# Gated linear attention plus biased attention layer with gated convolutional feed-forward

A Trainium2 kernel in Tile, and a series of changes to it. Each change is traced through the code, then its result is given.

The kernel keeps most activations transposed with features on partitions, and splits most fp32 matmul operands into a rounded F32R part and a remainder, so `mm3` forms a product from three matmuls. Most weights arrive through `jobs`: `stream` loads two jobs ahead on the sync queue into tag `wr` and splits them into tags `wh` and `wl`, each tag of three slots, runs a job's matmuls into tiles of tag `bank` (8 PSUM banks), evacuates them, and then runs the steps attached to the job. Those steps carry the chunked recurrent attention (`decay`, `keys`, `gla_a`, `gla_b`) and the softmax attention (`att_a`, `att_b`, `att_c`), whose bias is spread through the DRAM tile `fd`. Working tiles share tag `u` with `N_U` = 75 slots, and constants live in single-slot tiles of `cst`. Waits between engines and DMAs come from the tracked reads and writes of each tile, and a slot is passed on once every access to its earlier tile is done.

## The inputs

The reference program's inputs, by name, type and shape:

~~~text
x: float32 [1, 512, 1024]
rel_bias: float32 [32, 8]
norm_mix: float32 [1, 1024]
w_in: float32 [1, 1024, 6672]
w_lr_up: float32 [1, 16, 512]
b_forget: float32 [1, 512]
gla_out_norm: float32 [1, 1024]
w_branch_gla: float32 [1, 1024, 1024]
w_branch_moba: float32 [1, 512, 1024]
w_out: float32 [1, 1024, 1024]
norm_ffn: float32 [1, 1024]
w_up: float32 [1, 1024, 5632]
conv_w: float32 [1, 3, 5632]
conv_b: float32 [1, 5632]
w_down: float32 [1, 2816, 1024]
norm_final: float32 [1024]
~~~

## The kernel

This version passes the check below.

~~~python
import math
from contextlib import ExitStack
import concourse.bass as bass
import concourse.masks as masks
import concourse.mybir as mybir
F32 = mybir.dt.float32
F32R = mybir.dt.float32r
BF16 = mybir.dt.bfloat16
I32 = mybir.dt.int32
ACT = mybir.ActivationFunctionType
OP = mybir.AluOpType
P = 128
T = 512
NT = T // P
D = 1024
KD = D // P
GH, DK, DV, RANK = 4, 128, 256, 16
TAU = 16.0
MH, DH = 8, 64
FF = 2816
NF = FF // P
EPS = 1e-6
NEG = -1e30
BUCKETS, MAXDIST = 32, 128
C_QA, C_KA, C_VA, C_RA, C_LR = 0, 512, 1024, 2048, 3072
C_QB, C_KB, C_VB, C_G = 3088, 3600, 4112, 4624
V_GMIX, V_BF, V_GON, V_GFFN, V_CB, V_CW = 0, 8, 12, 20, 28, 72
V_N = V_CW + 3 * 2 * NF
N_U, N_WR, N_WS = 75, 3, 3
AHEAD, N_IDLE, LAST, GLA_STEP = 2, 9, 3, 2
def hybrid_layer(tc, xT, vecs, rel_bias, onehot, w_qa, w_t, w_lr, w_va, w_vb, w_lr_up,
                 w_gla, w_moba, w_out, w_up, w_down, g_fin, out):
    nc = tc.nc
    with ExitStack() as ctx:
        pool = lambda *a, **k: ctx.enter_context(tc.tile_pool(*a, **k))
        cst = pool(name="cst", bufs=1)
        wp = pool(name="wp", bufs=1)
        up = pool(name="up", bufs=1)
        sp = pool(name="sp", bufs=1)
        ps = pool(name="ps", bufs=1, space=bass.MemoryType.PSUM)
        dr = pool(name="dr", bufs=1, space=bass.MemoryType.DRAM)
        def U(name, dt=F32):
            return up.tile([P, T], dt, name=name, tag="u", bufs=N_U)
        def bank(name):
            return ps.tile([P, T], F32, name=name, tag="bank", bufs=8)
        def small(name, n=4):
            return sp.tile([P, n], F32, name=name, tag=f"small{n}", bufs=16)
        def split(hi, lo, src):
            nc.scalar.activation(hi, src, ACT.Copy)
            nc.vector.tensor_tensor(lo, src, hi.bitcast(F32), OP.subtract)
        def pair(name, src):
            h, l = U(f"{name}_h", F32R), U(f"{name}_l", F32R)
            split(h, l, src)
            return h, l
        def mm3(o, a, b, start, stop):
            (ah, al), (bh, bl) = a, b
            nc.tensor.matmul(o, ah, bh, start=start, stop=False)
            nc.tensor.matmul(o, ah, bl, start=False, stop=False)
            nc.tensor.matmul(o, al, bh, start=False, stop=stop)
        def cut(t, sl):
            return t[0][:, sl], t[1][:, sl]
        jobs = []
        def job(name, src, run, after=None):
            jobs.append([name, src, run, after or []])
        def load(j):
            name, src = jobs[j][:2]
            raw = wp.tile([P, 1024], F32, name=f"{name}_r", tag="wr", bufs=N_WR)
            hi = wp.tile([P, 1024], F32R, name=f"{name}_h", tag="wh", bufs=N_WS)
            lo = wp.tile([P, 1024], F32R, name=f"{name}_l", tag="wl", bufs=N_WS)
            nc.sync.dma_start(raw, src)
            split(hi, lo, raw)
            jobs[j][1] = (hi, lo)
        loaded = 0
        def ahead(n):
            nonlocal loaded
            while loaded < min(n, len(jobs)):
                load(loaded)
                loaded += 1
        def stream():
            for n in range(len(jobs)):
                ahead(n + 1 + AHEAD)
                jobs[n][2](jobs[n][1])
                for step in jobs[n][3]:
                    step()
        zero = cst.tile([P, T], BF16, name="zero")
        nc.vector.memset(zero, 0.0)
        idle = bank("idle")
        for _ in range(N_IDLE):
            nc.tensor.matmul(idle, zero[:, 0:P], zero, start=True, stop=True)
        warm = small("warm")
        nc.scalar.activation(warm, zero[:, 0:NT], ACT.Exp)
        vec = cst.tile([P, V_N], F32, name="vec")
        xraw, wq, hT = [], [], []
        nc.sync.dma_start(vec[:, 0:V_CB], vecs[:, 0:V_CB])
        for k in range(KD):
            xr, wr = U(f"xr{k}"), U(f"wqr{k}")
            nc.sync.dma_start(xr, xT[k])
            nc.sync.dma_start(wr, w_qa[k])
            xraw.append(xr)
            wq.append(wr)
        lr_raw = cst.tile([P, KD, RANK], F32, name="lr_raw")
        nc.sync.dma_start(lr_raw, w_lr)
        wlu = cst.tile([2 * RANK, GH * DK], F32, name="wlu")
        nc.sync.dma_start(wlu, w_lr_up)
        wqs = []
        for k in range(KD):
            g = vec[:, V_GMIX + k : V_GMIX + k + 1]
            h, l = U(f"hh{k}", F32R), U(f"hl{k}", F32R)
            wh, wl = U(f"wqh{k}", F32R), U(f"wql{k}", F32R)
            nc.scalar.activation(h, xraw[k], ACT.Copy, scale=g)
            nc.vector.scalar_tensor_tensor(l, xraw[k], g, h.bitcast(F32), OP.mult, OP.subtract)
            split(wh, wl, wq[k])
            hT.append((h, l))
            wqs.append((wh, wl))
        ident = cst.tile([P, P], F32, name="ident")
        masks.make_identity(nc, ident)
        ones = cst.tile([P, 1], F32, name="ones")
        nc.gpsimd.memset(ones, 1.0)
        mhalf = cst.tile([P, NT], F32, name="mhalf")
        nc.gpsimd.memset(mhalf, -0.5)
        chain = cst.tile([P, T], F32, name="chain")
        nc.gpsimd.memset(chain, 1.0)
        nc.gpsimd.memset(chain[:, 0:T:P], 0.0)
        causal = cst.tile([P, GH, P], F32, name="causal")
        nc.gpsimd.memset(causal, 1.0)
        nc.gpsimd.affine_select(causal, causal, pattern=[[0, GH], [1, P]], compare_op=OP.is_ge, fill=0.0, base=0,
                                channel_multiplier=-1)
        def rsqrt(name, ss, n, n_cols):
            r = small(name, n_cols)
            nc.vector.tensor_scalar(r, ss, 1.0 / n, EPS, OP.mult, OP.add)
            nc.gpsimd.tensor_tensor(r, r, mhalf[:, :n_cols], OP.pow)
            return r
        def rms_col(name, sq):
            st = bank(f"{name}_st")
            for i in range(NT):
                nc.tensor.matmul(st[:, i : i + 1], sq[:, bass.ts(i, P)], ones, start=True, stop=True)
            return rsqrt(f"{name}_c", st[:, 0:NT], D, NT)
        def rms_row(name, col, row):
            b = bank(f"{name}_b")
            for i in range(NT):
                nc.tensor.matmul(b[:, bass.ts(i, P)], col[:, i : i + 1].broadcast_to([P, P]), ident,
                                 start=True, stop=True)
            nc.vector.tensor_copy(row, b)
        sq = None
        for k in range(KD):
            s = U(f"sq{k}")
            nc.gpsimd.tensor_tensor(s, xraw[k], xraw[k], OP.mult)
            if k == 0:
                sq = s
            else:
                nc.gpsimd.tensor_tensor(sq, sq, s, OP.add)
        qa_ps = [bank(f"qa{m}") for m in range(GH)]
        for k in range(KD):
            for m in range(GH):
                mm3(qa_ps[m], cut(wqs[k], bass.ts(m, P)), hT[k], k == 0, k == KD - 1)
        lr = cst.tile([P, KD, 2 * RANK], F32R, name="lr")
        nc.scalar.activation(lr[:, :, 0:RANK], lr_raw, ACT.Copy)
        nc.vector.tensor_tensor(lr[:, :, RANK:], lr_raw, lr[:, :, 0:RANK].bitcast(F32), OP.subtract)
        lr_ps = bank("lr_ps")
        for k in range(KD):
            nc.tensor.matmul(lr_ps[: 2 * RANK, :], lr[:, k, :], hT[k][0], start=k == 0, stop=False)
            nc.tensor.matmul(lr_ps[: 2 * RANK, :], lr[:, k, :], hT[k][1], start=False, stop=k == KD - 1)
        rrow = cst.tile([P, T], F32, name="rrow")
        rcol = rms_col("n1", sq)
        alr = U("alr")
        qa = {}
        def norm_row():
            rms_row("n1", rcol, rrow)
            nc.vector.tensor_tensor(alr[: 2 * RANK, :], lr_ps[: 2 * RANK, :], rrow[: 2 * RANK, :], OP.mult)
            for m in range(GH):
                qa[m] = U(f"qaT{m}")
                nc.vector.scalar_tensor_tensor(qa[m], qa_ps[m], DK ** -0.5, rrow, OP.mult, OP.mult)
        FW = 3 * P
        fd = dr.tile([MH, P, FW], F32, name="fd")
        def bias_spread():
            nc.gpsimd.dma_start(vec[:, V_CB:], vecs[:, V_CB:])
            rb = cst.tile([BUCKETS, MH], F32, name="rb")
            nc.gpsimd.dma_start(rb, rel_bias)
            oh = U("oh")
            nc.gpsimd.dma_start(oh[:BUCKETS, : 2 * P], onehot)
            bias_ps = bank("bias_ps")
            nc.tensor.matmul(bias_ps[:MH, : 2 * P], rb, oh[:BUCKETS, : 2 * P], start=True, stop=True)
            fb = cst.tile([MH, FW], F32, name="fb")
            nc.gpsimd.memset(fb, NEG)
            nc.vector.tensor_copy(fb[:, 0 : 2 * P], bias_ps[:MH, 0 : 2 * P])
            nc.gpsimd.dma_start(fd[:, 0, :], fb)
            for h in range(MH):
                nc.gpsimd.dma_start(fd[h, 1:, :], fd[h, 0:1, :].broadcast_to([P - 1, FW]))
        def t_job(name, src, tiles, nk, evac, after=None):
            def run(w):
                o = bank(name)
                for k in range(nk):
                    mm3(o, cut(w, bass.ts(k, P)), tiles[k], k == 0, k == nk - 1)
                evac(o)
            job(name, src, run, after)
        def n_jobs(name, w_src, evac, afters=None):
            n = KD // 2
            os_ = []
            for j in range(n):
                def run(w, j=j):
                    if j == 0:
                        os_.extend(bank(f"{name}{i}") for i in range(NT))
                    for s in range(2):
                        k = 2 * j + s
                        for i in range(NT):
                            mm3(os_[i], cut(hT[k], bass.ts(i, P)), cut(w, bass.ts(s, T)), k == 0, k == KD - 1)
                    if j == n - 1:
                        for i in range(NT):
                            evac(i, os_[i])
                job(f"{name}{j}", w_src[j], run, (afters or {}).get(j))
        qt, kt, qd, ke, dec, ex = {}, {}, {}, {}, {}, {}
        v3 = lambda t: t.rearrange("p (c i) -> p c i", c=NT)
        def decay(h):
            z = bank(f"z{h}")
            nc.tensor.matmul(z, wlu[:, bass.ts(h, P)], alr[: 2 * RANK, :], start=True, stop=True)
            bf = vec[:, V_BF + h : V_BF + h + 1]
            e, m, b = U(f"e{h}"), U(f"m{h}"), U(f"b{h}")
            nc.scalar.activation(e, z, ACT.Abs, bias=bf)
            nc.vector.tensor_scalar(m, z, bf, 0.0, OP.add, OP.min)
            nc.scalar.activation(e, e, ACT.Exp, scale=-1.0)
            nc.scalar.activation(e, e, ACT.Ln, bias=1.0)
            nc.vector.tensor_tensor(m, m, e, OP.subtract)
            nc.vector.tensor_tensor_scan(b, chain, m, 0.0, OP.mult, OP.add)
            b3 = v3(b)
            d1, d2 = U(f"d1{h}"), U(f"d2{h}")
            nc.vector.tensor_tensor(v3(d1), b3, b3[:, :, P // 2 - 1 : P // 2].broadcast_to([P, NT, P]), OP.subtract)
            nc.vector.tensor_tensor(v3(d2), b3[:, :, P - 1 : P].broadcast_to([P, NT, P]), b3, OP.subtract)
            eb, eq = U(f"eb{h}"), U(f"eq{h}")
            nc.scalar.activation(eb, b, ACT.Exp, scale=1.0 / TAU)
            nc.scalar.activation(eq, d1, ACT.Exp, scale=1.0 / TAU)
            nc.scalar.activation(d1, d1, ACT.Exp, scale=-1.0 / TAU)
            nc.scalar.activation(d2, d2, ACT.Exp, scale=1.0 / TAU)
            dc = small(f"dec{h}")
            nc.vector.tensor_copy(dc, eb[:, P - 1 : T : P])
            dec[h] = dc
            nc.vector.tensor_tensor(eq, eq, qa[h], OP.mult)
            nc.vector.tensor_tensor(eb, eb, qa[h], OP.mult)
            qt[h] = eq
            qd[h] = pair(f"qd{h}", eb)
            ex[h] = d1, d2
        kas = {}
        def ka_evac(h):
            def f(o):
                if h == 0:
                    norm_row()
                kas[h] = U(f"kaT{h}")
                nc.vector.tensor_tensor(kas[h], o, rrow, OP.mult)
            return f
        def keys(h):
            d1, d2 = ex[h]
            nc.vector.tensor_tensor(d1, d1, kas[h], OP.mult)
            nc.vector.tensor_tensor(d2, d2, kas[h], OP.mult)
            kt[h], ke[h] = d1, d2
        va = {}
        def va_evac(half):
            def f(i, o):
                h, l = U(f"vah{half}{i}", F32R), U(f"val{half}{i}", F32R)
                r = rcol[:, i : i + 1]
                nc.scalar.activation(h, o, ACT.Copy, scale=r)
                nc.vector.scalar_tensor_tensor(l, o, r, h.bitcast(F32), OP.mult, OP.subtract)
                va[half, i] = (h, l)
            return f
        S = {}
        o_n, at, kes = {}, {}, {}
        def gla_a(c):
            tc_ = bass.ts(c, P)
            a_ps = bank(f"a_ps{c}")
            for h in range(GH):
                nc.tensor.matmul(a_ps[:, bass.ts(h, P)], kt[h][:, tc_], qt[h][:, tc_], start=True, stop=True)
            a = U(f"a{c}")
            nc.gpsimd.memset(a, 0.0)
            nc.vector.copy_predicated(a, causal.rearrange("p h i -> p (h i)").bitcast(I32), a_ps)
            at[c] = pair(f"at{c}", a)
            if c < NT - 1:
                ke_ps = bank(f"ke_ps{c}")
                for h in range(GH):
                    nc.tensor.transpose(ke_ps[:, bass.ts(h, P)], ke[h][:, tc_], ident)
                kes[c] = pair(f"ke{c}", ke_ps)
        def gla_b(c):
            tc_ = bass.ts(c, P)
            val = lambda h: cut(va[h // 2, c], bass.ts(h % 2, DV))
            if c < NT - 1:
                s_ps = [bank(f"s_ps{c}{i}") for i in range(2)]
                for h in range(GH):
                    mm3(s_ps[h // 2][:, bass.ts(h % 2, DV)], cut(kes[c], bass.ts(h, P)), val(h), True, True)
                for i in range(2):
                    s = U(f"s{c}{i}")
                    if c == 0:
                        nc.vector.tensor_copy(s, s_ps[i])
                    else:
                        for hh in range(2):
                            w_ = bass.ts(hh, DV)
                            nc.vector.scalar_tensor_tensor(s[:, w_], S[c, i][0][:, w_], dec[2 * i + hh][:, c : c + 1],
                                                           s_ps[i][:, w_], OP.mult, OP.add)
                    S[c + 1, i] = (s, pair(f"s{c}{i}", s))
            o_ps = [bank(f"o_ps{c}{i}") for i in range(2)]
            for h in range(GH):
                o = o_ps[h // 2][:, bass.ts(h % 2, DV)]
                mm3(o, cut(at[c], bass.ts(h, P)), val(h), True, c == 0)
                if c > 0:
                    mm3(o, cut(qd[h], tc_), cut(S[c, h // 2][1], bass.ts(h % 2, DV)), False, True)
            ss = small(f"ss{c}")
            for h in range(GH):
                junk = sp.tile([P, DV], F32, name=f"junk{c}{h}", tag="junk", bufs=2)
                nc.scalar.activation(junk, o_ps[h // 2][:, bass.ts(h % 2, DV)], ACT.Square, accum_out=ss[:, h : h + 1])
            r = rsqrt(f"ro{c}", ss, DV, GH)
            for i in range(2):
                n_ = U(f"on{c}{i}")
                for hh in range(2):
                    nc.vector.tensor_scalar(n_[:, bass.ts(hh, DV)], o_ps[i][:, bass.ts(hh, DV)],
                                            r[:, 2 * i + hh : 2 * i + hh + 1], None, OP.mult)
                o_n[c, i] = n_
        def rows(o, n, scale, name):
            t = U(name)
            for half in range(2):
                nc.vector.scalar_tensor_tensor(t[bass.ts(half, DH), :], o[bass.ts(n, DH), :], scale,
                                               rrow[bass.ts(n, DH), :], OP.mult, OP.mult)
            return t
        qs, ks, vb = {}, {}, {}
        def qb_evac(p):
            def f(o):
                for n in range(2):
                    d = rows(o, n, DH ** -0.5, f"qb2{p}{n}")
                    q = U(f"qs{p}{n}", F32R)
                    nc.scalar.activation(q, d, ACT.Copy)
                    nc.vector.tensor_tensor(q[DH:, :], d[DH:, :], q[DH:, :].bitcast(F32), OP.subtract)
                    qs[2 * p + n] = q
            return f
        def kb_evac(p):
            def f(o):
                for n in range(2):
                    ks[2 * p + n] = pair(f"kb{p}{n}", rows(o, n, 1.0, f"kb2{p}{n}"))
            return f
        def vb_evac(i, o):
            r = rcol[:, i : i + 1]
            for g in range(2):
                t = U(f"vb{g}{i}", F32R)
                t4 = t.rearrange("p (h s d) -> p h s d", h=4, s=2)
                o3 = o[:, bass.ts(g, 4 * DH)].rearrange("p (h d) -> p h d", h=4)
                nc.scalar.activation(t4[:, :, 0, :], o3, ACT.Copy, scale=r)
                nc.vector.scalar_tensor_tensor(t4[:, :, 1, :], o3, r, t4[:, :, 0, :].bitcast(F32), OP.mult, OP.subtract)
                vb[g, i] = t
        lg, pt, ob, biases = {}, {}, {}, {}
        def bias_load(h):
            bias = U(f"bias{h}")
            nc.gpsimd.dma_start(bias[:, 2 * P :], bass.AP(tensor=fd.tensor, offset=fd.offset + h * P * FW + P - 1,
                                                          ap=[[FW - 1, P], [1, 2 * P]]))
            nc.gpsimd.tensor_copy(bias[:, : 2 * P], bias[:, 2 * P : 2 * P + 1].broadcast_to([P, 2 * P]))
            biases[h] = bias
        def att_a(h):
            mx, sm = small(f"mx{h}"), small(f"sm{h}")
            b3, b20, b1 = bank(f"l3_{h}"), bank(f"l20_{h}"), bank(f"l1_{h}")
            rows_ = {}
            for i, l_ps in ((3, b3), (2, b20[:, P:]), (0, b20[:, :P]), (1, b1)):
                w_ = P * (i + 1)
                q = qs[h][:, bass.ts(i, P)]
                nc.tensor.matmul(l_ps[:, :w_], q, ks[h][0][:, :w_], start=True, stop=False)
                nc.tensor.matmul(l_ps[:, :w_], q, ks[h][1][:, :w_], start=False, stop=True)
                l = U(f"lg{h}{i}")
                nc.vector.tensor_tensor_reduce(l[:, :w_], l_ps[:, :w_], biases[h][:, T - w_:], 1.0, -3e38,
                                               OP.add, OP.max, mx[:, i : i + 1])
                rows_[i] = l
            nc.vector.tensor_scalar(mx, mx, -1.0, None, OP.mult)
            for i in range(NT):
                w_ = P * (i + 1)
                nc.scalar.activation(rows_[i][:, :w_], rows_[i][:, :w_], ACT.Exp, bias=mx[:, i : i + 1],
                                     accum_out=sm[:, i : i + 1])
            nc.vector.reciprocal(sm, sm)
            for i in range(NT):
                w_ = P * (i + 1)
                nc.vector.tensor_scalar(rows_[i][:, :w_], rows_[i][:, :w_], sm[:, i : i + 1], None, OP.mult)
            lg[h] = rows_
        def att_b(h):
            pt[h] = []
            for j in range(NT):
                w_ = T - P * j
                p_ps = bank(f"p_ps{h}{j}")
                for i in range(j, NT):
                    nc.tensor.transpose(p_ps[:, bass.ts(i - j, P)], lg[h][i][:, bass.ts(j, P)], ident)
                ph, pl = U(f"ph{h}{j}", F32R), U(f"pl{h}{j}", F32R)
                split(ph[:, :w_], pl[:, :w_], p_ps[:, :w_])
                pt[h].append((ph[:, :w_], pl[:, :w_]))
        def att_c(h):
            if h % 2 == 0:
                ob[h // 2] = U(f"obh{h // 2}", F32R), U(f"obl{h // 2}", F32R)
            o = bank(f"ob_ps{h}")
            for j in range(NT):
                v = vb[h // 4, j][:, bass.ts(h % 4, P)]
                for s in range(2):
                    nc.tensor.matmul(o[:, P * j :], v, pt[h][j][s], start=j == 0 and s == 0, stop=j == NT - 1 and s == 1)
            lo = U(f"obx{h}")
            sl = bass.ts(h % 2, DH)
            oh_, ol_ = ob[h // 2]
            nc.scalar.activation(lo[sl, :], o[DH:, :], ACT.Copy)
            nc.vector.tensor_tensor(lo[sl, :], o[:DH, :], lo[sl, :], OP.add)
            split(oh_[sl, :], ol_[sl, :], lo[sl, :])
        ras, gts, oa = {}, {}, {}
        def row_evac(d, m, name):
            def f(o):
                d[m] = U(f"{name}{m}")
                nc.vector.tensor_tensor(d[m], o, rrow, OP.mult)
            return f
        def oa_fin(m):
            s = U(f"sg{m}")
            nc.scalar.activation(s, ras[m], ACT.Sigmoid)
            nc.vector.scalar_tensor_tensor(s, ras[m], vec[:, V_GON + m : V_GON + m + 1], s, OP.mult, OP.mult)
            t_ps = bank(f"oaT{m}")
            w_ = bass.ts(m % 4, P)
            for c in range(NT):
                nc.tensor.transpose(t_ps[:, bass.ts(c, P)], o_n[c, m // 4][:, w_], ident)
            nc.vector.tensor_tensor(s, t_ps, s, OP.mult)
            oa[m] = pair(f"oa{m}", s)
        mix, h2T, x2T, x2 = {}, {}, {}, {}
        NM = MH * DH // P
        def bb_job(mm, after=None):
            def run(w):
                for s in range(2):
                    m = 2 * mm + s
                    o = bank(f"bb{m}")
                    for k in range(NM):
                        mm3(o, cut(w, bass.ts(s * NM + k, P)), ob[k], k == 0, k == NM - 1)
                    g = gts[KD + m]
                    nc.scalar.activation(g, g, ACT.Sigmoid)
                    nc.vector.tensor_tensor(g, o, g, OP.mult)
            job(f"bb{mm}", w_moba[mm], run, after)
        def ba_evac(m):
            def f(o):
                g = gts[m]
                nc.scalar.activation(g, g, ACT.Sigmoid)
                nc.vector.tensor_tensor(g, o, g, OP.mult)
                nc.vector.tensor_tensor(g, g, gts[KD + m], OP.add)
                mix[m] = pair(f"mix{m}", g)
            return f
        sq2 = {}
        def x_load(m):
            x2T[m] = U(f"x2T{m}")
            nc.sync.dma_start(x2T[m], xT[m])
        def out_evac(m):
            def f(o):
                t = x2T[m]
                nc.vector.tensor_tensor(t, o, t, OP.add)
                g = vec[:, V_GFFN + m : V_GFFN + m + 1]
                h, l = U(f"h2h{m}", F32R), U(f"h2l{m}", F32R)
                nc.scalar.activation(h, t, ACT.Copy, scale=g)
                nc.vector.scalar_tensor_tensor(l, t, g, h.bitcast(F32), OP.mult, OP.subtract)
                h2T[m] = (h, l)
                s = U(f"sq2{m}")
                nc.scalar.activation(s, t, ACT.Square)
                if m == 0:
                    sq2[0] = s
                else:
                    nc.gpsimd.tensor_tensor(sq2[0], sq2[0], s, OP.add)
            return f
        row2 = cst.tile([P, T], F32, name="row2")
        def x2_back(i, half):
            t_ps = bank(f"x2_ps{i}{half}")
            for q in range(4):
                nc.tensor.transpose(t_ps[:, bass.ts(q, P)], x2T[4 * half + q][:, bass.ts(i, P)], ident)
            x2[i, half] = U(f"x2{i}{half}")
            nc.scalar.activation(x2[i, half], t_ps, ACT.Copy)
        ys, gT, first = {}, {}, {}
        def up_evac(f, half):
            def run(o):
                if f == 0 and half == 0:
                    first["col"] = rms_col("n2", sq2[0])
                    first["o"] = o
                    return
                if f == 0:
                    rms_row("n2", first["col"], row2)
                    up_tile(f, 0, first["o"])
                up_tile(f, half, o)
            return run
        def up_tile(f, half, o):
            e = half * NF + f
            y, u = U(f"y{half}_{f}"), U(f"u{half}_{f}")
            w_ = lambda j: vec[:, V_CW + 3 * e + j : V_CW + 3 * e + j + 1]
            nc.vector.tensor_tensor(u, o, row2, OP.mult)
            nc.scalar.activation(y, u, ACT.Identity, scale=w_(2), bias=vec[:, V_CB + e : V_CB + e + 1])
            nc.vector.scalar_tensor_tensor(y[:, 1:], u[:, : T - 1], w_(1), y[:, 1:], OP.mult, OP.add)
            nc.vector.scalar_tensor_tensor(y[:, 2:], u[:, : T - 2], w_(0), y[:, 2:], OP.mult, OP.add)
            ys[half] = y
            if half:
                a, b = ys[0], ys[1]
                nc.scalar.activation(a, a, ACT.Silu)
                nc.vector.tensor_tensor(a, a, b, OP.mult)
                gT[f] = pair(f"g{f}", a)
        fo, wd = {}, {}
        gf = []
        def down_mm(f, i, half):
            mm3(fo[i, half], cut(gT[f], bass.ts(i, P)), cut(wd[f], bass.ts(half, T)), f == 0, f == NF - 1)
        def down_job(f):
            def run(w):
                if f == 0:
                    fo.update({(i, half): bank(f"fo{i}{half}") for i in range(NT) for half in range(2)})
                    for half in range(2):
                        t = U(f"gf{half}")
                        nc.sync.dma_start(t, g_fin[bass.ts(half, T)].partition_broadcast(P))
                        gf.append(t)
                wd[f] = w
                if f < NF - LAST:
                    for i in range(NT):
                        for half in range(2):
                            down_mm(f, i, half)
                if f == NF - 1:
                    for i in range(NT):
                        final(i)
            job(f"wd{f}", w_down[f], run)
        def final(i):
            s3 = small(f"s3{i}")
            for half in range(2):
                for f in range(NF - LAST, NF):
                    down_mm(f, i, half)
                r = x2[i, half]
                nc.vector.tensor_tensor(r, fo[i, half], r, OP.add)
                j_ = U(f"jf{i}{half}")
                nc.scalar.activation(j_, r, ACT.Square, accum_out=s3[:, half : half + 1])
            nc.vector.tensor_tensor(s3[:, 2:3], s3[:, 0:1], s3[:, 1:2], OP.add)
            r3 = rsqrt(f"r3{i}", s3[:, 2:3], D, 1)
            for half in range(2):
                r = x2[i, half]
                nc.vector.scalar_tensor_tensor(r, r, r3, gf[half], OP.mult, OP.mult)
                nc.sync.dma_start(out[bass.ts(i, P), bass.ts(half, T)], r)
        do = lambda f, *a: (lambda: f(*a))
        for h in range(GH):
            t_job(f"ka{h}", w_t[h], hT, KD, ka_evac(h), [do(decay, h), do(keys, h)])
        for half in range(2):
            n_jobs(f"va{half}", w_va[half], va_evac(half))
        gla = [[] for _ in range(12)]
        for c in range(NT):
            gla[GLA_STEP * c].append(do(gla_a, c))
            gla[GLA_STEP * c + 1].append(do(gla_b, c))
        gla[3].append(bias_spread)
        gla[9].append(do(bias_load, 0))
        gla[10].append(do(bias_load, 1))
        for p in range(MH // 2):
            t_job(f"qb{p}", w_t[4 + p], hT, KD, qb_evac(p), gla[2 * p])
            t_job(f"kb{p}", w_t[8 + p], hT, KD, kb_evac(p), gla[2 * p + 1])
        n_jobs("vb", w_vb, vb_evac, {j: gla[8 + j] for j in range(NT)})
        slots = [[] for _ in range(3 * KD + 4)]
        for h in range(MH):
            a = (h * 5) // 2
            slots[a].append(do(att_a, h))
            slots[a + 2].append(do(att_b, h))
            slots[a + 3].append(do(att_c, h))
            if h + 2 < MH:
                slots[a].append(do(bias_load, h + 2))
        for m in range(KD):
            slots[20 + m // 2].append(do(oa_fin, m))
        for m in range(KD):
            t_job(f"ra{m}", w_t[12 + m], hT, KD, row_evac(ras, m, "ra"), slots[m])
        for m in range(2 * KD):
            t_job(f"g{m}", w_t[20 + m], hT, KD, row_evac(gts, m, "gt"), slots[KD + m])
        for mm in range(KD // 2):
            bb_job(mm, [])
        for m in range(KD):
            t_job(f"ba{m}", w_gla[m], oa, KD, ba_evac(m), [do(x_load, m)])
        for m in range(KD):
            t_job(f"xo{m}", w_out[m], mix, KD, out_evac(m))
        for f in range(NF):
            t_job(f"ua{f}", w_up[f], h2T, KD, up_evac(f, 0), [do(x2_back, f // 2, f % 2)] if f < 2 * NT else None)
            t_job(f"ub{f}", w_up[NF + f], h2T, KD, up_evac(f, 1))
        for f in range(NF):
            down_job(f)
        stream()
def _onehot():
    import numpy as np
    d = np.arange(2 * P - 1, -1, -1)
    exact = BUCKETS // 2
    large = exact + (np.log(np.maximum(d, 1).astype(np.float32) / exact) / math.log(MAXDIST / exact)
                     * (BUCKETS - exact)).astype(np.int32)
    bucket = np.where(d < exact, d, np.minimum(large, BUCKETS - 1))
    return (np.arange(BUCKETS)[:, None] == bucket[None, :]).astype(np.float32)
def _layout(i):
    import numpy as np
    i = {k: np.asarray(v) for k, v in i.items()}
    w_in = i["w_in"][0]
    def cols(w):
        k, m = w.shape
        return w.reshape(k // P, P, m // P, P).transpose(2, 1, 0, 3).reshape(m // P, P, k)
    def rows(w):
        k, m = w.shape
        return w.reshape(k // (2 * P), 2, P, m).transpose(0, 2, 1, 3).reshape(k // (2 * P), P, 2 * m)
    def vec(v):
        return v.reshape(-1, P).T
    onehot = _onehot()
    x = i["x"][0]
    seg = lambda a, n: w_in[:, a : a + n]
    w_t = np.concatenate([cols(seg(C_KA, 512)), cols(seg(C_QB, 512)), cols(seg(C_KB, 512)), cols(seg(C_RA, 1024)),
                          cols(seg(C_G, 2048))], axis=0)
    cw = i["conv_w"][0].reshape(3, 2 * NF, P).transpose(2, 1, 0).reshape(P, 2 * NF * 3)
    vecs = np.concatenate([vec(i["norm_mix"][0]), vec(i["b_forget"][0]), vec(i["gla_out_norm"][0]),
                           vec(i["norm_ffn"][0]), vec(i["conv_b"][0]), cw], axis=1)
    arrays = dict(
        xT=x.T.reshape(KD, P, T),
        vecs=vecs,
        rel_bias=i["rel_bias"],
        onehot=onehot,
        w_qa=seg(C_QA, 512).reshape(KD, P, 512),
        w_t=w_t,
        w_lr=seg(C_LR, RANK).reshape(KD, P, RANK).transpose(1, 0, 2),
        w_va=np.stack([rows(seg(C_VA, 512)), rows(seg(C_VA + 512, 512))]),
        w_vb=rows(seg(C_VB, 512)),
        w_lr_up=np.concatenate([i["w_lr_up"][0]] * 2, axis=0),
        w_gla=cols(i["w_branch_gla"][0]),
        w_moba=cols(i["w_branch_moba"][0]).reshape(KD // 2, 2, P, MH * DH).transpose(0, 2, 1, 3),
        w_out=cols(i["w_out"][0]),
        w_up=cols(i["w_up"][0]),
        w_down=i["w_down"][0].reshape(NF, P, D),
        g_fin=i["norm_final"],
    )
    return {k: np.ascontiguousarray(v) for k, v in arrays.items()}
def kernel(**inputs):
    import numpy as np
    import concourse.bacc as bacc
    import concourse.tile as tile
    from concourse.bass_utils import run_bass_kernel_spmd
    nc = bacc.Bacc("TRN2", target_bir_lowering=False, num_devices=1)
    arrays = _layout(inputs)
    aps = [nc.dram_tensor(k, v.shape, mybir.dt.from_np(v.dtype), kind="ExternalInput").ap() for k, v in arrays.items()]
    out = nc.dram_tensor("out", (T, D), F32, kind="ExternalOutput").ap()
    with tile.TileContext(nc, schedule_with_timeline_sim=True) as tc:
        hybrid_layer(tc, *aps, out)
    r = run_bass_kernel_spmd(nc, [arrays], core_ids=[0])
    return r.results[0]["out"].reshape(1, T, D)
~~~

## The check

Each version is built for the chip and then run in the instruction-level simulator with its race detector on. The run must end, and the outputs must be finite and agree with the reference within bounds. A version can fail by a data race (a PSUM bank conflict among them), a semaphore race, a deadlock, NaN or inf, wrong values, a read of memory that it has not written, or a refusal by the build. The simulator fills memory that was never written with NaN and refuses most reads of bytes that still belong to an earlier tile. Tile gives a tile its slot at its first write; tiles of one tag take their slots in the order in which the code first writes them, while other ready work may be reordered; a deadlock over slots is found when the kernel is built.

## Change 1, to the kernel above

~~~diff
--- before.py
+++ after.py
@@ -46,8 +46,8 @@
         def small(name, n=4):
             return sp.tile([P, n], F32, name=name, tag=f"small{n}", bufs=16)
         def split(hi, lo, src):
-            nc.scalar.activation(hi, src, ACT.Copy)
-            nc.vector.tensor_tensor(lo, src, hi.bitcast(F32), OP.subtract)
+            return (nc.scalar.activation(hi, src, ACT.Copy).ins,
+                    nc.vector.tensor_tensor(lo, src, hi.bitcast(F32), OP.subtract).ins)
         def pair(name, src):
             h, l = U(f"{name}_h", F32R), U(f"{name}_l", F32R)
             split(h, l, src)
@@ -68,7 +68,8 @@
             hi = wp.tile([P, 1024], F32R, name=f"{name}_h", tag="wh", bufs=N_WS)
             lo = wp.tile([P, 1024], F32R, name=f"{name}_l", tag="wl", bufs=N_WS)
             nc.sync.dma_start(raw, src)
-            split(hi, lo, raw)
+            with tc.issue_after(start[0]), tc.issue_after(start[1]):
+                split(hi, lo, raw)
             jobs[j][1] = (hi, lo)
         loaded = 0
         def ahead(n):
@@ -98,6 +99,11 @@
             nc.sync.dma_start(wr, w_qa[k])
             xraw.append(xr)
             wq.append(wr)
+        nc.sync.dma_start(vec[:, V_CB:], vecs[:, V_CB:])
+        rb = cst.tile([BUCKETS, MH], F32, name="rb")
+        nc.sync.dma_start(rb, rel_bias)
+        oh = U("oh")
+        nc.sync.dma_start(oh[:BUCKETS, : 2 * P], onehot)
         lr_raw = cst.tile([P, KD, RANK], F32, name="lr_raw")
         nc.sync.dma_start(lr_raw, w_lr)
         wlu = cst.tile([2 * RANK, GH * DK], F32, name="wlu")
@@ -109,7 +115,7 @@
             wh, wl = U(f"wqh{k}", F32R), U(f"wql{k}", F32R)
             nc.scalar.activation(h, xraw[k], ACT.Copy, scale=g)
             nc.vector.scalar_tensor_tensor(l, xraw[k], g, h.bitcast(F32), OP.mult, OP.subtract)
-            split(wh, wl, wq[k])
+            start = split(wh, wl, wq[k])
             hT.append((h, l))
             wqs.append((wh, wl))
         ident = cst.tile([P, P], F32, name="ident")
@@ -154,8 +160,9 @@
             for m in range(GH):
                 mm3(qa_ps[m], cut(wqs[k], bass.ts(m, P)), hT[k], k == 0, k == KD - 1)
         lr = cst.tile([P, KD, 2 * RANK], F32R, name="lr")
-        nc.scalar.activation(lr[:, :, 0:RANK], lr_raw, ACT.Copy)
-        nc.vector.tensor_tensor(lr[:, :, RANK:], lr_raw, lr[:, :, 0:RANK].bitcast(F32), OP.subtract)
+        with tc.issue_after(start[0]), tc.issue_after(start[1]):
+            nc.scalar.activation(lr[:, :, 0:RANK], lr_raw, ACT.Copy)
+            nc.vector.tensor_tensor(lr[:, :, RANK:], lr_raw, lr[:, :, 0:RANK].bitcast(F32), OP.subtract)
         lr_ps = bank("lr_ps")
         for k in range(KD):
             nc.tensor.matmul(lr_ps[: 2 * RANK, :], lr[:, k, :], hT[k][0], start=k == 0, stop=False)
@@ -173,11 +180,6 @@
         FW = 3 * P
         fd = dr.tile([MH, P, FW], F32, name="fd")
         def bias_spread():
-            nc.gpsimd.dma_start(vec[:, V_CB:], vecs[:, V_CB:])
-            rb = cst.tile([BUCKETS, MH], F32, name="rb")
-            nc.gpsimd.dma_start(rb, rel_bias)
-            oh = U("oh")
-            nc.gpsimd.dma_start(oh[:BUCKETS, : 2 * P], onehot)
             bias_ps = bank("bias_ps")
             nc.tensor.matmul(bias_ps[:MH, : 2 * P], rb, oh[:BUCKETS, : 2 * P], start=True, stop=True)
             fb = cst.tile([MH, FW], F32, name="fb")
@@ -307,29 +309,33 @@
             for i in range(2):
                 n_ = U(f"on{c}{i}")
                 for hh in range(2):
-                    nc.vector.tensor_scalar(n_[:, bass.ts(hh, DV)], o_ps[i][:, bass.ts(hh, DV)],
-                                            r[:, 2 * i + hh : 2 * i + hh + 1], None, OP.mult)
+                    nc.scalar.activation(n_[:, bass.ts(hh, DV)], o_ps[i][:, bass.ts(hh, DV)], ACT.Copy,
+                                         scale=r[:, 2 * i + hh : 2 * i + hh + 1])
                 o_n[c, i] = n_
-        def rows(o, n, scale, name):
-            t = U(name)
-            for half in range(2):
-                nc.vector.scalar_tensor_tensor(t[bass.ts(half, DH), :], o[bass.ts(n, DH), :], scale,
-                                               rrow[bass.ts(n, DH), :], OP.mult, OP.mult)
-            return t
         qs, ks, vb = {}, {}, {}
         def qb_evac(p):
             def f(o):
+                d = U(f"qb{p}")
+                nc.vector.scalar_tensor_tensor(d, o, DH ** -0.5, rrow, OP.mult, OP.mult)
                 for n in range(2):
-                    d = rows(o, n, DH ** -0.5, f"qb2{p}{n}")
                     q = U(f"qs{p}{n}", F32R)
-                    nc.scalar.activation(q, d, ACT.Copy)
-                    nc.vector.tensor_tensor(q[DH:, :], d[DH:, :], q[DH:, :].bitcast(F32), OP.subtract)
+                    hi, lo = bass.ts(n, DH), bass.ts(1 - n, DH)
+                    nc.scalar.activation(q[hi, :], d[hi, :], ACT.Copy)
+                    nc.vector.tensor_tensor(q[lo, :], d[hi, :], q[hi, :].bitcast(F32), OP.subtract)
                     qs[2 * p + n] = q
             return f
         def kb_evac(p):
             def f(o):
+                d = U(f"kb{p}")
+                nc.vector.tensor_tensor(d, o, rrow, OP.mult)
                 for n in range(2):
-                    ks[2 * p + n] = pair(f"kb{p}{n}", rows(o, n, 1.0, f"kb2{p}{n}"))
+                    h, l = U(f"kbh{p}{n}", F32R), U(f"kbl{p}{n}", F32R)
+                    own, other = bass.ts(n, DH), bass.ts(1 - n, DH)
+                    nc.scalar.activation(h[own, :], d[own, :], ACT.Copy)
+                    nc.scalar.activation(h[other, :], d[own, :], ACT.Copy)
+                    nc.vector.tensor_tensor(l[own, :], d[own, :], h[own, :].bitcast(F32), OP.subtract)
+                    nc.scalar.activation(l[other, :], l[own, :].bitcast(F32), ACT.Copy)
+                    ks[2 * p + n] = (h, l)
             return f
         def vb_evac(i, o):
             r = rcol[:, i : i + 1]
@@ -522,14 +528,14 @@
                 nc.sync.dma_start(out[bass.ts(i, P), bass.ts(half, T)], r)
         do = lambda f, *a: (lambda: f(*a))
         for h in range(GH):
-            t_job(f"ka{h}", w_t[h], hT, KD, ka_evac(h), [do(decay, h), do(keys, h)])
+            t_job(f"ka{h}", w_t[h], hT, KD, ka_evac(h), [do(decay, h - 1), do(keys, h - 1)] if h else None)
         for half in range(2):
-            n_jobs(f"va{half}", w_va[half], va_evac(half))
+            n_jobs(f"va{half}", w_va[half], va_evac(half),
+                   {0: [do(decay, GH - 1), do(keys, GH - 1)], 2: [bias_spread]} if half == 0 else None)
         gla = [[] for _ in range(12)]
         for c in range(NT):
             gla[GLA_STEP * c].append(do(gla_a, c))
             gla[GLA_STEP * c + 1].append(do(gla_b, c))
-        gla[3].append(bias_spread)
         gla[9].append(do(bias_load, 0))
         gla[10].append(do(bias_load, 1))
         for p in range(MH // 2):
~~~

The change adds `tc.issue_after` edges, moves the `vec` tail, `rb` and `oh` loads to the start, rebuilds `qb_evac` and `kb_evac` by partition halves, and shifts `decay`, `keys` and `bias_spread`. Two things are to be checked: whether each half of `qs` meets the matching half of `ks` in `att_a` for both heads of a pair, and whether the early `oh` leaves tag `u` enough slots.

`qb_evac` writes one 128-row `d`, with head n of the pair in rows `bass.ts(n, DH)`. `q[hi, :]` gets that head rounded and `q[lo, :]` gets `d[hi, :]` minus it, so both halves of `qs` hold head n; the rounded part sits in rows 0-63 for n = 0 and 64-127 for n = 1. `kb_evac` fills both halves of `h` from `d[own, :]` and copies `l[own, :]` to `l[other, :]`. All 128 rows are written and the halves of `h`, and of `l`, are equal, so `att_a` sums the whole query against `h` and `l` whichever half is rounded.

Tag `u` sees 16 `xr`/`wqr`, `oh`, 32 split tiles, 8 `sq`, `alr`, four `qaT` and `kaT0`: 63. `kaT1` and the nine tiles of `decay(0)` make 73 of 75 without any release. Beyond that, 40 tiles (`xr`, `wqr`, `wqh`, `wql`, `sq`) have only earlier readers and free their slots. At `decay(3)` 44 tiles are live, `oh` included, and `bias_ps` after job `va02` is its last reader.

Verdict: it passes the check.

Result: the version passed the check.

## Change 2, on top of change 1

~~~diff
--- before.py
+++ after.py
@@ -160,9 +160,8 @@
             for m in range(GH):
                 mm3(qa_ps[m], cut(wqs[k], bass.ts(m, P)), hT[k], k == 0, k == KD - 1)
         lr = cst.tile([P, KD, 2 * RANK], F32R, name="lr")
-        with tc.issue_after(start[0]), tc.issue_after(start[1]):
-            nc.scalar.activation(lr[:, :, 0:RANK], lr_raw, ACT.Copy)
-            nc.vector.tensor_tensor(lr[:, :, RANK:], lr_raw, lr[:, :, 0:RANK].bitcast(F32), OP.subtract)
+        nc.scalar.activation(lr[:, :, 0:RANK], lr_raw, ACT.Copy)
+        nc.vector.tensor_tensor(lr[:, :, RANK:], lr_raw, lr[:, :, 0:RANK].bitcast(F32), OP.subtract)
         lr_ps = bank("lr_ps")
         for k in range(KD):
             nc.tensor.matmul(lr_ps[: 2 * RANK, :], lr[:, k, :], hT[k][0], start=k == 0, stop=False)
@@ -180,6 +179,10 @@
         FW = 3 * P
         fd = dr.tile([MH, P, FW], F32, name="fd")
         def bias_spread():
+            rb = cst.tile([BUCKETS, MH], F32, name="rb")
+            nc.gpsimd.dma_start(rb, rel_bias)
+            oh = U("oh")
+            nc.gpsimd.dma_start(oh[:BUCKETS, : 2 * P], onehot)
             bias_ps = bank("bias_ps")
             nc.tensor.matmul(bias_ps[:MH, : 2 * P], rb, oh[:BUCKETS, : 2 * P], start=True, stop=True)
             fb = cst.tile([MH, FW], F32, name="fb")
~~~

The change drops the `tc.issue_after` block around the `lr` split and has `bias_spread` allocate and load its own `rb` and `oh`, the earlier tiles of those names staying in place. Two things are to be checked: whether the second `rb` can obtain a slot in `cst` beside the first, and whether the `lr` split can be placed freely without blocking work that `lr_ps` needs.

`bias_spread` assigns `rb` and `oh`, so both names are local there and the `bias_ps` matmul reads the new tiles. The outer `rb` is then touched only by `nc.sync.dma_start(rb, rel_bias)`. `cst` has `bufs=1` and neither `rb` names a tag, so both use their `name="rb"` as tag and share one slot of 32 bytes per partition. That slot is released once the outer DMA is done, a DMA that waits for no tile, and the second `rb` takes it at its gpsimd load. The outer `oh` likewise gives back its slot of tag `u` after its own DMA.

The `lr` split reads `lr_raw`, whose load sits on the sync queue behind loads that fill 17 of the 75 `u` slots and wait for no release. Placed early, the split can hold the scalar queue until that DMA lands and the vector queue until the activation after it is done, and the DMA needs neither queue. The two instructions write columns 0-15 and 16-31 of `lr`, all 32, and the `lr_ps` matmuls wait for both as readers of `lr`.

Verdict: it passes the check.

Result: the version passed the check.

## Change 3, to the kernel above

~~~diff
--- before.py
+++ after.py
@@ -522,14 +522,14 @@
                 nc.sync.dma_start(out[bass.ts(i, P), bass.ts(half, T)], r)
         do = lambda f, *a: (lambda: f(*a))
         for h in range(GH):
-            t_job(f"ka{h}", w_t[h], hT, KD, ka_evac(h), [do(decay, h), do(keys, h)])
+            t_job(f"ka{h}", w_t[h], hT, KD, ka_evac(h), [do(decay, h - 1), do(keys, h - 1)] if h else None)
         for half in range(2):
-            n_jobs(f"va{half}", w_va[half], va_evac(half))
+            n_jobs(f"va{half}", w_va[half], va_evac(half),
+                   {0: [do(decay, GH - 1), do(keys, GH - 1)], 2: [bias_spread]} if half == 0 else None)
         gla = [[] for _ in range(12)]
         for c in range(NT):
             gla[GLA_STEP * c].append(do(gla_a, c))
             gla[GLA_STEP * c + 1].append(do(gla_b, c))
-        gla[3].append(bias_spread)
         gla[9].append(do(bias_load, 0))
         gla[10].append(do(bias_load, 1))
         for p in range(MH // 2):
~~~

The change runs `decay` and `keys` for each head one job later, and moves `bias_spread` from `gla[3]` to the third job of the first `va` half. Two things are to be checked: whether tag `bank` can supply `z3` and `bias_ps` while the four `va0` accumulators are open, and whether `kt`, `qt`, `ke` and `dec` are set for all heads before `gla_a` and `gla_b` use them.

Tag `bank` has 8 slots. Job `va00` opens four accumulators, kept until the evacuation in `va03`. The bank of `ka3` is freed by the multiply in `ka_evac(3)`, earlier in code. `z3` follows `va00` as a fifth tile; it needs `wlu` and `alr`, and is freed by the `ACT.Abs` activation and the `tensor_scalar` that read it. `bias_ps` follows `va02`, again as a fifth tile; it needs `rb` and `oh`, and is freed by the copy into `fb`. Neither reads a `va0` accumulator, so neither waits for the four to close.

Jobs 0-3 are `ka0` to `ka3`, 4-11 the two `va` halves, and 12 is `qb0`. `decay(h)` and `keys(h)` now run after jobs 1, 2, 3 and 4. `qa` and `alr` come from `norm_row` in job 0 and `kas[h]` from job h, so every input exists. `qt`, `dec`, `kt` and `ke` are complete for four heads after job 4, while `gla_a(0)` comes after job 12. `fd` is filled after job 6, and `bias_load(0)` reads it after job 21.

Verdict: it passes the check.

Result: the version passed the check.

## Change 4, to the kernel above

~~~diff
--- before.py
+++ after.py
@@ -173,7 +173,6 @@
         FW = 3 * P
         fd = dr.tile([MH, P, FW], F32, name="fd")
         def bias_spread():
-            nc.gpsimd.dma_start(vec[:, V_CB:], vecs[:, V_CB:])
             rb = cst.tile([BUCKETS, MH], F32, name="rb")
             nc.gpsimd.dma_start(rb, rel_bias)
             oh = U("oh")
~~~

The change deletes the DMA in `bias_spread` that loads `vec[:, V_CB:]` from `vecs`. Two things are to be checked: whether `rb` and `oh` still land before the `bias_ps` matmul reads them, and whether every column of `vec` that `up_tile` reads, at `V_CB + e` and from `V_CW` on, has been written by some instruction before the read.

`bias_spread` still issues `nc.gpsimd.dma_start(rb, rel_bias)` and the load of `oh[:BUCKETS, : 2 * P]`. The `bias_ps` matmul reads exactly these two tiles and waits for both loads, so that place holds.

`vec` has `V_N` = 72 + 3 * 44 = 204 columns. The one instruction left that writes it is `nc.sync.dma_start(vec[:, 0:V_CB], vecs[:, 0:V_CB])`, which fills columns 0 to 27 because `V_CB` is 28. The slices at `V_GMIX`, `V_BF`, `V_GON` and `V_GFFN` end at column 27, so everything up to the feed-forward part reads written columns.

In job `ub0`, `up_evac` calls `up_tile(0, 0, first["o"])` with e = 0. Its activation with `ACT.Identity` takes `bias=vec[:, V_CB + e : V_CB + e + 1]`, column 28, and `scale=w_(2)`, column 72 + 2 = 74. Neither column has a writer, so no wait can order a write before this read. The activation reads bytes of `vec` that were never written; whatever those bytes hold would serve as convolution weight and bias.

Verdict: it reads memory that it has not written, or goes out of bounds.

Result: the version read memory that it had not written, or went out of bounds.

~~~text
RuntimeError: Attempt to read data for sbuf tensor vec_86 (id: 8) accessed memory that's uninitialized
~~~
